# A change to a kernel

A Trainium2 kernel in Tile for eight cores. Each change is traced through the code before it is run; then its result is given, and at the end why.

## The inputs

From the reference program:

~~~python
D_MODEL = 1024
BATCH = 1
SEQ = 1024
DEPTH = 2
HEAD_DIM = 64
SWA_HEADS = 8
SWA_KV_HEADS = 2
SWA_WINDOW = 128
SWA_BLOCK = SWA_WINDOW
RWKV_HEADS = 8
RWKV_DIM = RWKV_HEADS * HEAD_DIM
RWKV_W_LORA = 64
RWKV_A_LORA = 64
RWKV_G_LORA = 128
RWKV_GN_EPS = 64e-5
NSA_HEADS = 16
NSA_KV_HEADS = 4
CMP_LEN = 32
CMP_STRIDE = 16
CMP_HIDDEN = 256
SEL_LEN = 64
N_SEL = 8
NSA_WINDOW = 256
NSA_QBLOCK = 64
N_BRANCH = 3
D_FF = 2816
CONV_WIDTH = 3
NORM_EPS = 1e-6
N_EVEN = (DEPTH + 1) // 2
N_ODD = DEPTH // 2
SWA_Q_COLS = SWA_HEADS * HEAD_DIM
SWA_KV_COLS = SWA_KV_HEADS * HEAD_DIM
SWA_COLS = SWA_Q_COLS + 2 * SWA_KV_COLS
RWKV_SPLITS = (RWKV_DIM, RWKV_DIM, RWKV_DIM, RWKV_W_LORA, RWKV_A_LORA, RWKV_G_LORA)
RWKV_COLS = sum(RWKV_SPLITS)
HY_COLS = SWA_COLS + RWKV_COLS
HY_OUT = SWA_Q_COLS + RWKV_DIM
NSA_KV_COLS = NSA_KV_HEADS * HEAD_DIM
NSA_SPLITS = (NSA_HEADS * HEAD_DIM,) + (NSA_KV_COLS,) * 6 + (NSA_HEADS * N_BRANCH,)
NSA_COLS = sum(NSA_SPLITS)
~~~

The reference program's inputs, by name, type and shape, before any split over the cores:

~~~text
x: bfloat16 [1, 1024, 1024]
mix_pre_g: bfloat16 [2, 1024]
mix_post_g: bfloat16 [2, 1024]
ffn_pre_g: bfloat16 [2, 1024]
ffn_post_g: bfloat16 [2, 1024]
hy_w_in: bfloat16 [1, 1024, 2560]
hy_w_out: bfloat16 [1, 1024, 1024]
swa_sinks: bfloat16 [1, 8]
rwkv_mu: bfloat16 [1, 1792]
rwkv_w0: bfloat16 [1, 512]
rwkv_w2: bfloat16 [1, 64, 512]
rwkv_a0: bfloat16 [1, 512]
rwkv_a2: bfloat16 [1, 64, 512]
rwkv_g2: bfloat16 [1, 128, 512]
rwkv_k_k: bfloat16 [1, 512]
rwkv_k_a: bfloat16 [1, 512]
rwkv_r_k: bfloat16 [1, 8, 64]
rwkv_ln_g: bfloat16 [1, 512]
rwkv_ln_b: bfloat16 [1, 512]
nsa_w_in: bfloat16 [1, 1024, 2608]
nsa_w_out: bfloat16 [1, 1024, 1024]
nsa_cmp_pos_k: bfloat16 [1, 32, 64]
nsa_cmp_w1_k: bfloat16 [1, 32, 64, 256]
nsa_cmp_w2_k: bfloat16 [1, 256, 64]
nsa_cmp_pos_v: bfloat16 [1, 32, 64]
nsa_cmp_w1_v: bfloat16 [1, 32, 64, 256]
nsa_cmp_w2_v: bfloat16 [1, 256, 64]
ffn_w_up: bfloat16 [2, 1024, 5632]
ffn_conv_w: bfloat16 [2, 3, 2816]
ffn_conv_b: bfloat16 [2, 2816]
ffn_w_down: bfloat16 [2, 2816, 1024]
~~~

## The kernel

This version passes the check below. Parts that the changes do not touch are left out, as marked.

~~~python
import numpy as np
import ml_dtypes
from concourse import mybir
import concourse.bass as bass
from concourse.kernels.custom_comms import mesh
BF = mybir.dt.bfloat16
F32 = mybir.dt.float32
I32 = mybir.dt.int32
ACT = mybir.ActivationFunctionType
ALU = mybir.AluOpType
AX = mybir.AxisListType.X
GROUPS = [list(range(8))]
ds = bass.ds
NEG = -1e30
SELV = 3e38
def input_shard_spec():
    return {"x": (None, ("core_a", "core_b", "hbm"), None)}
def _bf(a):
    return np.asarray(a, np.float32).astype(ml_dtypes.bfloat16)
def _tables():
    t = {}
    t["ident"] = _bf(np.eye(128))
# ... lines 23 to 39 left out
    t["mlow"] = _bf(np.tile((same & (s > u)).astype(np.float32), (1, 4)))
    sc = np.ones((128, 512), np.float32)
# ... lines 42 to 122 left out
def kernel(tc, ins, outs):
    nc = tc.nc
    V, S, G, PE, SY = nc.vector, nc.scalar, nc.gpsimd, nc.tensor, nc.sync
# ... lines 126 to 128 left out
    par = ppe % 2
    with tc.sbuf_pool(name="st", bufs=1) as st, tc.sbuf_pool(name="w1", bufs=1) as wp, \
            tc.sbuf_pool(name="tmp", bufs=2) as tp, \
            tc.psum_pool(name="pb", bufs=4) as pb, tc.psum_pool(name="pd", bufs=2) as pd:
        def PB(shape, dt=F32):
            return pb.tile(shape, dt, tag="b", name="psb")
        def PD(shape, dt=F32):
            return pd.tile(shape, dt, tag="d", name="psd")
        def load_const(n, dt, pre=None, parts=None):
            a = tabs[n]
            src = a[:, :] if pre is None else a[ds(pre, 1)].rearrange("o p f -> p (o f)")
            t = st.tile([src.shape[0], src.shape[1]], dt, name="c_" + n)
            SY.dma_start(out=t[:], in_=src)
            return t
        def mm(out, l, r, a=True, z=True):
            return PE.matmul(out, l, r, start=a, stop=z)
        x = st.tile([128, 1024], F32, name="xres")
        xb = tp.tile([128, 1024], BF, name="xb", tag="b2k", bufs=4)
        SY.dma_start(out=xb[:], in_=ins["x"][0])
        def row_bc(ap, n, name, pool=tp, tag=None):
            t = pool.tile([128, n], BF, name=name, tag=tag or name)
            SY.dma_start(out=t[:], in_=ap.to_broadcast([128, n]) if False else ap.partition_broadcast(128))
            return t
        def grow(nm, l):
            return row_bc(ins[nm][l], 1024, "grow", wp, tag="gpre" if "pre" in nm else "gpost")
        g_mix_pre = grow("mix_pre_g", 0)
        ident = load_const("ident", BF)
        w_in = wp.tile([128, 8, 652], BF, tag="w_up", name="w_in")
        hw = ins["hy_w_in"][0].rearrange("(n p) c -> p n c", p=128)
        g4 = pid // 4
        for o, src in ((0, 768 + pid * 64), (64, 1280 + pid * 64), (128, 640 + g4 * 64), (192, 1792 + pid * 64),
                       (256, pid * 64), (320, 512 + g4 * 64)):
            SY.dma_start(out=w_in[:, :, o:o + 64], in_=hw[:, :, ds(src, 64)])
        SY.dma_start(out=w_in[:, :, 384:640], in_=hw[:, :, 2304:2560])
        NCOL = 24
        cb16 = st.tile([128, NCOL], BF, name="cb16")
        V.memset(cb16[:], 0.0)
        def col(c, p0, src, n):
            SY.dma_start(out=cb16[p0:p0 + n, c:c + 1], in_=src.rearrange("(p o) -> p o", o=1))
        mu = ins["rwkv_mu"][0]
# ... lines 169 to 179 left out
        SY.dma_start(out=cb16[:, 9:10], in_=ins["swa_sinks"][0][ds(pid, 1)].partition_broadcast(128))
        cols = st.tile([128, NCOL], F32, name="cols")
        V.tensor_copy(cols[:], cb16[:])
        omu = st.tile([128, 4], F32, name="omu")
        V.tensor_scalar(out=omu[:], in0=cols[:, 0:4], scalar1=-1.0, scalar2=1.0, op0=ALU.mult, op1=ALU.add)
        half = st.tile([128, 2], F32, name="half")
        V.tensor_scalar(out=half[:], in0=cols[:, 4:6], scalar1=0.5, scalar2=None, op0=ALU.mult)
        oka = st.tile([128, 1], F32, name="oka")
        V.tensor_scalar(out=oka[:], in0=cols[:, 7:8], scalar1=-1.0, scalar2=1.0, op0=ALU.mult, op1=ALU.add)
        sink = cols[:, 9:10]
        w2a = st.tile([128, 64], BF, name="w2a")
        SY.dma_start(out=w2a[0:64, :], in_=ins["rwkv_w2"][0][:, ds(pid * 64, 64)])
        SY.dma_start(out=w2a[64:128, :], in_=ins["rwkv_a2"][0][:, ds(pid * 64, 64)])
        g2 = st.tile([128, 64], BF, name="g2")
        SY.dma_start(out=g2[:], in_=ins["rwkv_g2"][0][:, ds(pid * 64, 64)])
# ... lines 195 to 203 left out
        def sync_after(inst, dep):
            tc.add_manual_dep(inst.ins, dep.ins.name,
                              mybir.DependencyInfo(mybir.DependencyClass.Sync, mybir.DependencyReason.DATA),
                              reason="bulk load order")
        def load_wout(src, split, deps=None):
            t = wp.tile([128, 8, 1024], BF, tag="w_out", name="w_out")
            if split:
                for e in range(2):
                    SY.dma_start(out=t[64 * e:64 * e + 64, :, :],
                                 in_=src[512 * e:512 * e + 512, :].rearrange("(n p) c -> p n c", p=64))
            else:
                d = SY.dma_start(out=t[:], in_=src.rearrange("(n p) c -> p n c", p=128))
                if deps is not None:
                    deps.append(d)
            return t
        def load_dn(l, i, deps=None):
            dn = ins["ffn_w_down"][l].rearrange("(r q) c -> q r c", r=8)
            n = 128 if i < 2 else 96
            t = wp.tile([128, 8, 1024], BF, tag="w_out" if i == 2 else "w_dn%d" % i, name="w_dn%d" % i)
            d = SY.dma_start(out=t[0:n], in_=dn[128 * i:128 * i + n])
            if deps is not None:
                deps.append(d)
            return t
        def load_ffn(l, deps=None):
            d = {}
            wd = [load_dn(l, 0, deps), load_dn(l, 1, deps)]
            up = ins["ffn_w_up"][l].rearrange("(n p) c -> p n c", p=128)
            wu = wp.tile([128, 8, 704], BF, tag="w_up", name="w_up")
            SY.dma_start(out=wu[:, :, 0:352], in_=up[:, :, ds(pid * 352, 352)])
            SY.dma_start(out=wu[:, :, 352:704], in_=up[:, :, ds(2816 + pid * 352, 352)])
            cv16 = wp.tile([128, 3, 4], BF, tag="cv16", name="cv16")
            cv = wp.tile([128, 3, 4], F32, tag="cv", name="cv")
            V.memset(cv16[:], 0.0)
            for i in range(3):
                n = 128 if i < 2 else 96
                SY.dma_start(out=cv16[0:n, i, 0:3],
                             in_=ins["ffn_conv_w"][l][:, ds(pid * 352 + 128 * i, n)].rearrange("j p -> p j"))
                SY.dma_start(out=cv16[0:n, i, 3:4],
                             in_=ins["ffn_conv_b"][l][ds(pid * 352 + 128 * i, n)].rearrange("(p o) -> p o", o=1))
            V.tensor_copy(cv[:], cv16[:])
            wd.append(load_dn(l, 2, None))
            d.update(wu=wu, cv=cv, wd=wd, post=lambda: grow("ffn_post_g", l))
            return d
        g_mix_post = grow("mix_post_g", 0)
        w_out = load_wout(ins["hy_w_out"][0], True)
        ffn = load_ffn(0)
        V.tensor_copy(x[:], xb[:])
        ss0 = st.tile([128, 2], F32, name="ss0")
        def rsqrt(v, n):
            ti = tp.tile([128, 8], I32, name="rs_i")
            y = tp.tile([128, 3, 8], F32, name="rs_y")
            a = tp.tile([128, 2, 8], F32, name="rs_a")
            V.tensor_scalar(out=ti[:, :n], in0=v.bitcast(I32), scalar1=1, scalar2=None, op0=ALU.logical_shift_right)
            V.tensor_scalar(out=y[:, 0, :n].bitcast(I32), in0=ti[:, :n], scalar1=-1.0, scalar2=1597463007.0,
                            op0=ALU.mult, op1=ALU.add)
            for m, c in enumerate((3.0, 12.0)):
                V.tensor_tensor(out=a[:, 0, :n], in0=y[:, m, :n], in1=y[:, m, :n], op=ALU.mult)
                V.tensor_tensor(out=a[:, 1, :n], in0=a[:, 0, :n], in1=v, op=ALU.mult)
                V.scalar_tensor_tensor(out=y[:, m + 1, :n], in0=a[:, 1, :n], scalar=c, in1=y[:, m, :n],
                                       op0=ALU.subtract, op1=ALU.mult)
            return y[:, 2, :n]
        def rsqrt1(ss):
            v = tp.tile([128, 1], F32, name="q_v")
            h = tp.tile([128, 1], F32, name="q_h")
            V.tensor_scalar(out=h[:], in0=ss[:, 0:1], scalar1=0.25, scalar2=256e-6, op0=ALU.mult, op1=ALU.add)
            V.scalar_tensor_tensor(out=v[:], in0=ss[:, 1:2], scalar=0.25, in1=h[:], op0=ALU.mult, op1=ALU.add)
            ti = tp.tile([128, 1], I32, name="q_i")
            y = tp.tile([128, 3], F32, name="q_y")
            a = tp.tile([128, 2], F32, name="q_a")
            V.tensor_scalar(out=ti[:], in0=v[:].bitcast(I32), scalar1=1, scalar2=None, op0=ALU.logical_shift_right)
            V.tensor_scalar(out=y[:, 0:1].bitcast(I32), in0=ti[:], scalar1=-1.0, scalar2=1597463007.0,
                            op0=ALU.mult, op1=ALU.add)
            for n, c in enumerate((3.0, 12.0)):
                V.scalar_tensor_tensor(out=a[:, n:n + 1], in0=y[:, n:n + 1], scalar=v[:], in1=y[:, n:n + 1],
                                       op0=ALU.mult, op1=ALU.mult)
                V.scalar_tensor_tensor(out=y[:, n + 1:n + 2], in0=a[:, n:n + 1], scalar=c, in1=y[:, n:n + 1],
                                       op0=ALU.subtract, op1=ALU.mult)
            return y[:, 2:3]
        def halves(ss, src, ns=(0, 1)):
            for n in ns:
                junk = tp.tile([128, 512], BF, name="junk")
                S.activation(junk[:], src(n), ACT.Square, accum_out=ss[:, n:n + 1])
        def H(t, n):
            return t[:, 512 * n:512 * n + 512]
        def gather_h(g, ss=None):
            if ss is None:
                ss = tp.tile([128, 2], F32, name="ss")
                halves(ss, lambda n: H(x, n))
            xg = tp.tile([128, 1024], BF, name="xg", tag="b2k", bufs=4)
            r = rsqrt1(ss)
            V.tensor_tensor(out=H(xg, 0), in0=H(x, 0), in1=H(g, 0), op=ALU.mult)
            G.tensor_tensor(out=H(xg, 1), in0=H(x, 1), in1=H(g, 1), op=ALU.mult)
            dg = tp.tile([128, 128], BF, name="dg")
            V.tensor_scalar(out=dg[:], in0=ident[:], scalar1=r, scalar2=None, op0=ALU.mult)
            out = []
            for n in range(2):
                pt = PB([128, 4, 128])
                for k in range(4):
                    mm(pt[:, k, :], xg[:, 512 * n + 128 * k:512 * n + 128 * k + 128], dg[:])
                mine = tp.tile([128, 4, 128], BF, name="mine")
                if n == 0:
                    V.tensor_copy(mine[:], pt[:])
                else:
                    S.activation(mine[:], pt[:], ACT.Copy)
                hT = wp.tile([128, 8, 4, 128], BF, tag="hT%d" % n, name="hT%d" % n)
                mesh.tile_mesh_allgather_device(tc, hT[:], mine[:], "R p k t -> S p R k t", replica_groups=GROUPS)
                out.append(hT)
            return out
        def post_add(pm, g, want=True):
            ss = tp.tile([128, 2], F32, name="ss")
            mg = tp.tile([128, 1024], F32, name="mg", tag="f4k")
            halves(ss, lambda n: pm[:, n, :])
            for n in range(2):
                V.tensor_tensor(out=H(mg, n), in0=pm[:, n, :], in1=H(g, n), op=ALU.mult)
            r = rsqrt1(ss)
            s2 = tp.tile([128, 2], F32, name="ss") if want else None
            for n in range(2):
                V.scalar_tensor_tensor(out=H(x, n), in0=H(mg, n), scalar=r, in1=H(x, n), op0=ALU.mult, op1=ALU.add)
                if want:
                    halves(s2, lambda _: H(x, n), (n,))
            return s2
        def fl(t):
            return t[:].rearrange("p a b -> p (a b)")
        def proj(ps, w, c0, m, hT, part=None):
            for kh in ((0, 1) if part is None else (part,)):
                for hf in range(2):
                    for k in range(4):
                        mm(ps[0:m, hf, :], w[:, 4 * kh + k, c0:c0 + m], hT[kh][:, 4 * hf:4 * hf + 4, k, :],
                           kh + k == 0, kh == 1 and k == 3)
        def proj2(w, hT, c0, c1, m=128):
            ps = [PD([128, 2, 512]), PD([128, 2, 512])]
            for part in range(2):
                for p_, c in zip(ps, (c0, c1)):
                    proj(p_, w, c, m, hT, part)
            return ps
        def layer0(hT):
            with tc.sbuf_pool(name="l0", bufs=1) as L, tc.sbuf_pool(name="l0t", bufs=2) as lt:
                TAGS = dict(thw="u1", Lx="u1", Apa="u1", tha="u2", Apb="u2", ld="u3", ATa="u3", Lc="u4", ATb="u4",
                            lo="u5", Xa="u5", vT="u6", Xb="u6")
                def T(shape, name, dt=BF):
                    return L.tile(shape, dt, name=name, tag=TAGS.get(name, name))
                ps, ps_lo = proj2(w_in, hT, 0, 384)
                t1 = tp.tile([128, 1024], F32, name="t1", tag="f4k")
                S.activation(t1[:], fl(ps), ACT.Copy, scale=omu[:, 0:1])
                r = T([128, 512], "r")
                k = T([128, 512], "k")
                for dst, a in ((r, 0), (k, 64)):
                    V.scalar_tensor_tensor(out=dst[0:64, 1:512], in0=fl(ps)[a:a + 64, 0:511], scalar=cols[a:a + 64, 0:1],
                                           in1=t1[a:a + 64, 1:512], op0=ALU.mult, op1=ALU.add)
# ... lines 353 to 356 left out
                def shifted(c0, ci, name, ps=None):
                    if ps is None:
                        ps = PD([128, 2, 512])
                        proj(ps, w_in, c0, 128, hT)
                    t1 = tp.tile([128, 1024], F32, name="t1", tag="f4k")
                    S.activation(t1[:], fl(ps), ACT.Copy, scale=omu[:, ci:ci + 1])
                    o = T([128, 1024], name)
                    V.scalar_tensor_tensor(out=o[:, 1:1024], in0=fl(ps)[:, 0:1023], scalar=cols[:, ci:ci + 1],
                                           in1=t1[:, 1:1024], op0=ALU.mult, op1=ALU.add)
                    V.tensor_copy(o[:, 0:1], t1[:, 0:1])
                    return o
# ... lines 368 to 386 left out
                EP = T([128, 512], "EP")
                S.activation(EP[:], Lc[:], ACT.Exp)
                EN = T([128, 512], "EN")
                S.activation(EN[:], Lc[:], ACT.Exp, scale=-1.0)
                EX = T([128, 512], "EX")
                S.activation(EX[:], Lx[:], ACT.Exp)
                EC = T([128, 8], "EC", F32)
# ... lines 394 to 422 left out
                AR = T([128, 4, 2, 128], "AR")
# ... lines 424 to 449 left out
                AM = T([128, 8, 512], "AM")
                Ap = [T([128, 8, 128], "Apa"), T([128, 8, 128], "Apb")]
                ApT = [T([128, 8, 128], "ATa"), T([128, 8, 128], "ATb")]
                X = [T([128, 8, 128], "Xa"), T([128, 8, 128], "Xb")]
# ... lines 454 to 514 left out
                X = X[xi]
                MT = T([64, 2, 8, 64], "MT")
# ... lines 517 to 527 left out
                RT = T([64, 8, 128], "RT")
# ... lines 529 to 554 left out
                O = T([128, 8, 128], "O")
                for h in range(2):
# ... lines 557 to 564 left out
                    mean = lt.tile([128, 4], F32, name="mean")
                    V.reduce_sum(mean[:], py[:], axis=AX)
                    V.tensor_scalar(out=mean[:], in0=mean[:], scalar1=1.0 / 64, scalar2=None, op0=ALU.mult)
                    yc = lt.tile([128, 4, 64], F32, name="yc")
                    bc = lambda a: a.rearrange("p (c o) -> p c o", o=1).to_broadcast([128, 4, 64])
                    V.tensor_tensor(out=yc[:], in0=py[:], in1=bc(mean[:]), op=ALU.subtract)
                    ysq = lt.tile([128, 4, 64], F32, name="ysq")
                    S.activation(ysq[:], yc[:], ACT.Square)
                    var = lt.tile([128, 4], F32, name="var")
# ... lines 574 to 579 left out
                    vb = lt.tile([128, 4, 64], F32, name="vb")
# ... lines 581 to 613 left out
                for a in range(2):
# ... lines 615 to 618 left out
                    PT = lt.tile([128, 8, 128], BF, name="swaPT")
# ... lines 620 to 623 left out
                    for b in range(4):
                        i = 4 * a + b
                        if i > 0:
                            mm(pO[:, i, :], PT[:, 2 * b, :], Vt[:, i - 1, 0:64], True, False)
                        mm(pO[:, i, :], PT[:, 2 * b + 1, :], Vt[:, i, 0:64], i == 0, True)
                V.tensor_tensor(out=O[:, :, 0:64], in0=pO[:],
                                in1=rec[:].rearrange("p (c o) -> p c o", o=1).to_broadcast([128, 8, 64]), op=ALU.mult)
                pt = PB([128, 8, 128], BF)
                for i in range(8):
                    PE.transpose(pt[:, i, :], O[:, i, :], ident[:])
                os_ = tp.tile([128, 8, 128], BF, name="os_", tag="b2k", bufs=4)
                V.tensor_copy(os_[:, 0:4], pt[:, 0:4])
                S.activation(os_[:, 4:8], pt[:, 4:8], ACT.Copy)
                orc = tp.tile([128, 8, 128], BF, name="orc", tag="b2k", bufs=4)
                mesh.tile_mesh_alltoall_device(tc, orc[:], os_[:], replica_groups=GROUPS)
                pm = PD([128, 2, 512])
                for n in range(2):
                    for kk in range(8):
                        mm(pm[:, n, :], orc[:, kk, :], w_out[:, kk, 512 * n:512 * n + 512], kk == 0, kk == 7)
                return post_add(pm, g_mix_post)
        def ffn_layer(f, g, ss, want=True):
            hT = gather_h(g, ss)
            wu, cv, wd = f["wu"], f["cv"], f["wd"]
            recs = []
            for i in range(3):
                m = 128 if i < 2 else 96
                if i == 0:
                    pg, pv = proj2(wu, hT, 0, 352)
                else:
                    pg = PD([128, 2, 512])
                    proj(pg, wu, 128 * i, m, hT)
                c1 = tp.tile([128, 1024], F32, name="c1", tag="f4k")
                S.activation(c1[0:m], fl(pg)[0:m], ACT.Identity, scale=cv[0:m, i, 2:3], bias=cv[0:m, i, 3:4])
                V.scalar_tensor_tensor(out=c1[0:m, 1:1024], in0=fl(pg)[0:m, 0:1023], scalar=cv[0:m, i, 1:2],
                                       in1=c1[0:m, 1:1024], op0=ALU.mult, op1=ALU.add)
                V.scalar_tensor_tensor(out=c1[0:m, 2:1024], in0=fl(pg)[0:m, 0:1022], scalar=cv[0:m, i, 0:1],
                                       in1=c1[0:m, 2:1024], op0=ALU.mult, op1=ALU.add)
                ge = tp.tile([128, 1024], BF, name="ge", tag="b2k", bufs=4)
                S.activation(ge[0:m], c1[0:m], ACT.Gelu_apprx_tanh)
                if i > 0:
                    pv = PD([128, 2, 512])
                    proj(pv, wu, 352 + 128 * i, m, hT)
                ac = tp.tile([128, 8, 128], BF, name="ac", tag="b2k", bufs=4)
                V.tensor_tensor(out=ac[0:m].rearrange("p a b -> p (a b)"), in0=fl(pv)[0:m], in1=ge[0:m], op=ALU.mult)
                rc = tp.tile([128, 8, 128], BF, name="rc", tag="rc%d" % i, bufs=1)
                mesh.tile_mesh_alltoall_device(tc, rc[0:m], ac[0:m], replica_groups=GROUPS)
                recs.append(rc)
            pm = PD([128, 2, 512])
            def dn(i, kk, n):
                m = 128 if i < 2 else 96
                return mm(pm[:, n, :], recs[i][0:m, kk, :], wd[i][0:m, kk, 512 * n:512 * n + 512],
                          i == 0 and kk == 0, i == 2 and kk == 7)
            for i in range(2):
                for kk in range(8):
                    for n in range(2):
                        dn(i, kk, n)
            for n in range(2):
                for kk in range(8):
                    last = dn(2, kk, n)
            return post_add(pm, f["post"](), want), last
        halves(ss0, lambda n: H(xb, n))
        hT = gather_h(g_mix_pre, ss0)
        ss = layer0(hT)
        ss, last = ffn_layer(ffn, grow("ffn_pre_g", 0), ss)
        g_mix_pre = grow("mix_pre_g", 1)
        nw = wp.tile([128, 8, 652], BF, tag="w_up", name="w_in")
        nsw = ins["nsa_w_in"][0].rearrange("(n p) c -> p n c", p=128)
        gq = pid // 2
        nd = SY.dma_start(out=nw[:, :, 0:256], in_=nsw[:, :, ds(gq * 256, 256)])
        sync_after(nd, last)
        for j, o in enumerate((1024, 1280, 1536, 2048, 1792, 2304)):
            SY.dma_start(out=nw[:, :, 256 + 64 * j:320 + 64 * j], in_=nsw[:, :, ds(o + gq * 64, 64)])
        SY.dma_start(out=nw[:, :, 640:652], in_=nsw[:, :, ds(2560 + gq * 12, 12)])
        with tc.sbuf_pool(name="l1", bufs=1) as L, tc.sbuf_pool(name="l1t", bufs=2) as np1:
            def T(shape, name, dt=BF):
                return L.tile(shape, dt, name=name)
            def LC(n, dt, pre=None, rows=None, dst=None):
                a = tabs[n]
                src = a[:, :] if pre is None else a[ds(pre, 1)].rearrange("o p f -> p (o f)")
                if dst is None:
                    t = T([src.shape[0], src.shape[1]], "c_" + n, dt)
                    dst = t[:]
                else:
                    t = None
                SY.dma_start(out=dst, in_=src)
                return t
            parS = pid % 2
            Q = T([128, 4, 4, 128], "Q")
            ksT = T([128, 1024], "ksT")
            kwT = T([75, 1280], "kwT")
            kcT = T([74, 64], "kcT")
            LC("qcon", BF, gq, dst=Q[64:128].rearrange("p a b c -> p (a b c)"))
            LC("kcon", BF, dst=ksT[64:128, :])
            LC("kwcon", BF, dst=kwT[64:75, :])
            LC("kccon", BF, dst=kcT[64:74, :])
            tri = LC("tri", BF, parS)
            triT = LC("triT", BF, parS)
# ... lines 721 to 732 left out
            for nm in ("k", "v"):
                w1 = T([128, 16, 256], "cw1" + nm)
                SY.dma_start(out=w1[:], in_=ins["nsa_cmp_w1_" + nm][0].rearrange("(m l) d f -> (l d) m f", l=2))
                w2 = T([128, 2, 64], "cw2" + nm)
                SY.dma_start(out=w2[:], in_=ins["nsa_cmp_w2_" + nm][0].rearrange("(a p) d -> p a d", p=128))
                po = T([128, 16], "cpo" + nm)
                pa = ins["nsa_cmp_pos_" + nm][0].rearrange("(m l) d -> l d m", l=2)
                for l in range(2):
                    SY.dma_start(out=po[64 * l:64 * l + 64, :], in_=pa[l])
                w1s.append(w1)
                w2s.append(w2)
                poss.append(po)
            pbias = T([128, 4], "pbias", F32)
            pp_ = PB([128, 4])
# ... lines 747 to 752 left out
            hT = gather_h(g_mix_pre, ss)
            hTd = [t[:].rearrange("p (i w) k t -> p w i k t", w=2) for t in hT]
            ps, ps2 = proj2(nw, hT, 256, 384)
            kc2 = [T([128, 1024], "kc2"), T([128, 1024], "vc2")]
            for a in range(2):
                sr = fl(ps)[64 * a:64 * a + 64, :]
                first = V.tensor_copy(kc2[a][0:64, :], sr)
                S.activation(kc2[a][64:128, 0:1023], sr[:, 1:1024], ACT.Copy)
            g_mix_post = grow("mix_post_g", 1)
            with_dep = []
            w_out = load_wout(ins["nsa_w_out"][0], False, with_dep)
            ffn = load_ffn(1, with_dep)
            for d in with_dep:
                sync_after(d, first)
            V.tensor_copy(ksT[0:64, :], fl(ps2)[0:64, :])
            S.activation(kwT[0:64, 256:1280], fl(ps2)[64:128, :], ACT.Copy)
            for m in range(2):
                pq = PB([128, 512])
                for k in range(8):
                    mm(pq[:], nw[:, k, 128 * m:128 * m + 128], hTd[k // 4][:, ds(par, 1), :, k % 4, :], k == 0, k == 7)
                for e in range(2):
                    dst = Q[0:64, :, 2 * m + e, :]
                    src = pq[64 * e:64 * e + 64, :].rearrange("p (i t) -> p i t", i=4)
                    if e == 0:
                        V.tensor_scalar(out=dst, in0=src, scalar1=0.125, scalar2=None, op0=ALU.mult)
                    else:
                        S.activation(dst, src, ACT.Copy, scale=0.125)
            vcm = T([64, 64], "vcm")
            for a in range(2):
# ... lines 782 to 787 left out
                for fh in range(2):
                    S.activation(hd[:, fh, :], ph[:, fh, :], ACT.Gelu_apprx_tanh, bias=pbias[:, 2 * a + fh:2 * a + fh + 1])
                po = PB([64, 64])
                for fh in range(2):
                    if a == 0:
                        mm(po[:, 0:63], w2s[0][:, fh, :], hd[:, fh, :], fh == 0, fh == 1)
                    else:
                        mm(po[0:63, :], hd[:, fh, :], w2s[1][:, fh, :], fh == 0, fh == 1)
                if a == 0:
                    V.tensor_copy(kcT[0:64, 0:63], po[:, 0:63])
                else:
                    V.tensor_copy(vcm[0:63, :], po[0:63, :])
            pg = PB([128, 4, 12])
            for i in range(4):
                for k in range(8):
                    mm(pg[:, i, :], hTd[k // 4][:, ds(par, 1), i, k % 4, :], nw[:, k, 640:652], k == 0, k == 7)
            gate = T([128, 4, 12], "gate", F32)
            S.activation(gate[:], pg[:], ACT.Tanh, scale=0.5)
            V.tensor_scalar(out=gate[:], in0=gate[:], scalar1=0.5, scalar2=0.5, op0=ALU.mult, op1=ALU.add)
            ps = PD([128, 2, 512])
            proj(ps, nw, 512, 128, hT)
            vv = T([128, 1024], "vv")
            V.tensor_copy(vv[:, 0:512], ps[:, 0, :])
            S.activation(vv[:, 512:1024], ps[:, 1, :], ACT.Copy)
            VS = T([128, 8, 65], "VS")
            VW = T([128, 10, 65], "VW")
# ... lines 814 to 825 left out
            NM = [T([128, 32], "NM%d" % i) for i in range(4)]
            NW = [T([128, 4], "NW%d" % i) for i in range(4)]
            def cmp_branch(i):
# ... lines 829 to 832 left out
                nm = np1.tile([128, 4], F32, name="cnm")
                V.reduce_max(nm[:], pc[:], axis=AX)
                V.tensor_scalar(out=nm[:], in0=nm[:], scalar1=-1e20, scalar2=None, op0=ALU.max)
                e4 = np1.tile([128, 4, 64], F32, name="e4")
                V.tensor_tensor(out=e4[:], in0=pc[:], in1=b4(nm[:]), op=ALU.subtract)
                S.activation(e4[:], e4[:], ACT.Exp)
                sm = np1.tile([128, 4], F32, name="csm")
# ... lines 840 to 842 left out
                pnb = np1.tile([128, 4, 64], BF, name="pnb")
                G.tensor_tensor(out=pnb[:], in0=e4[:], in1=b4(sm[:]), op=ALU.mult)
                e5 = np1.tile([128, 4, 64], F32, name="e5")
                V.tensor_tensor(out=e5[:], in0=e4[:], in1=b4(sm[:]), op=ALU.mult)
                pgs = np1.tile([128, 65], F32, name="pgs")
                V.memset(pgs[:, 0:1], 0.0)
                V.reduce_sum(pgs[:, 1:65], e5[:].rearrange("p r c -> p c r"), axis=AX)
                imp = np1.tile([128, 16], F32, name="imp")
                imb = np1.tile([128, 16], F32, name="imb")
# ... lines 852 to 855 left out
                m8 = np1.tile([128, 8], F32, name="m8")
# ... lines 857 to 867 left out
                pcs = np1.tile([64, 4, 128], BF, name="pcs")
# ... lines 869 to 872 left out
                oacc = np1.tile([128, 4, 64], F32, name="oacc", bufs=4)
# ... lines 874 to 888 left out
            def win_max(i):
                mx = np1.tile([128, 4], F32, name="wmx")
                for a in range(2):
                    pS = PD([128, 2, 512])
                    for b in range(2):
                        mm(pS[:, b, 0:384], Q[0:75, i, 2 * a + b, :], kwT[0:75, ds(par * 128 + 256 * i, 384)], True, False)
                        mm(pS[:, b, 0:384], ident[:], wm[:], False, True)
                    V.reduce_max(mx[:, 2 * a:2 * a + 2], pS[:, :, 0:384], axis=AX)
                V.tensor_scalar(out=NW[i][:], in0=mx[:], scalar1=-1.0, scalar2=None, op0=ALU.mult)
                put_max(i, 2)
            def sel_max(i):
                nk = 256 * (i + 1)
                hp = 2 if nk <= 512 else 1
                mx = np1.tile([128, 4], F32, name="smx")
# ... lines 903 to 919 left out
            def soft_pv(i, kind):
# ... lines 921 to 924 left out
                for b in range(nb):
# ... lines 926 to 938 left out
                    P = np1.tile([128, 4, 128], BF, name="Pexp", bufs=4)
# ... lines 940 to 943 left out
                sc = np1.tile([128, 4], F32, name="sc%d" % kind)
                V.reciprocal(sc[:], po[:, :, 64])
                V.tensor_tensor(out=sc[:], in0=sc[:], in1=gi[i][:, kind, :], op=ALU.mult)
                ot = np1.tile([128, 4, 64], F32, name="ot%d" % kind)
                V.tensor_tensor(out=ot[:], in0=po[:, :, 0:64], in1=b4(sc[:]), op=ALU.mult)
                return ot
            def finish(i, osl):
                ob = np1.tile([128, 256], BF, name="ob")
                V.tensor_tensor(out=ob[:].rearrange("p (a b) -> p a b", b=64), in0=oaccs[i][:], in1=osl[:], op=ALU.add)
                pot = PB([128, 2, 128], BF)
                for m in range(2):
                    PE.transpose(pot[:, m, :], ob[:, 128 * m:128 * m + 128], ident[:])
                for w in range(2):
                    V.tensor_copy(osd[:, 2 * i + w], pot[:])
# ... lines 958 to 963 left out
            for i in range(4):
                ow = soft_pv(i, 2)
                G.tensor_tensor(out=oaccs[i][:], in0=oaccs[i][:], in1=ow[:], op=ALU.add)
                if i < 3:
                    win_max(i + 1)
# ... lines 969 to 973 left out
            orv = T([128, 8, 2, 128], "orv")
            mesh.tile_mesh_alltoall_device(tc, orv[:].rearrange("p s a b -> p s (a b)"),
                                           osd[:].rearrange("p s a b -> p s (a b)"), replica_groups=GROUPS)
            pm = PD([128, 2, 512])
            orw = orv[:].rearrange("p (g w) a b -> p w g a b", w=2)
            for n in range(2):
                for kk in range(8):
                    mm(pm[:, n, :], orw[:, ds(par, 1), kk // 2, kk % 2, :], w_out[:, kk, 512 * n:512 * n + 512],
                       kk == 0, kk == 7)
            ss = post_add(pm, g_mix_post)
        ffn_layer(ffn, grow("ffn_pre_g", 1), ss, False)
        xo = tp.tile([128, 1024], BF, name="xo", tag="b2k", bufs=4)
        V.tensor_copy(xo[:], x[:])
        xa = wp.tile([128, 8, 1024], BF, tag="w_out", name="xa")
        mesh.tile_mesh_allgather_device(tc, xa[:], xo[:], "R p d -> S p R d", replica_groups=GROUPS)
        SY.dma_start(out=outs[0][0].rearrange("(r p) d -> p r d", p=128), in_=xa[:])
~~~

## The check

Each version is built for the chip and then run in the instruction-level simulator with its race detector on. The run must end, and the outputs must be finite and agree with the reference within bounds. A version can fail by a data race, a semaphore race, a deadlock, NaN or inf, wrong values, a read of memory that it has not written, or a refusal by the build. The simulator fills memory that was never written with NaN and refuses most reads of bytes that still belong to an earlier tile. Tile gives a tile its slot at its first write; tiles of one tag take their slots in the order in which the code first writes them, while other ready work may be reordered; a deadlock over slots is found when the kernel is built.

## Change 1, to the kernel above

~~~diff
--- before.py
+++ after.py
@@ -241,14 +241,18 @@
                 SY.dma_start(out=cv16[0:n, i, 3:4],
                              in_=ins["ffn_conv_b"][l][ds(pid * 352 + 128 * i, n)].rearrange("(p o) -> p o", o=1))
             V.tensor_copy(cv[:], cv16[:])
-            wd.append(load_dn(l, 2, None))
-            d.update(wu=wu, cv=cv, wd=wd, post=lambda: grow("ffn_post_g", l))
+            late = []
+            wd.append(load_dn(l, 2, late))
+            d.update(wu=wu, cv=cv, wd=wd, late=late)
             return d
         g_mix_post = grow("mix_post_g", 0)
         w_out = load_wout(ins["hy_w_out"][0], True)
         ffn = load_ffn(0)
         V.tensor_copy(x[:], xb[:])
-        ss0 = st.tile([128, 2], F32, name="ss0")
+        eps = st.tile([128, 1], F32, name="eps")
+        V.memset(eps[:], 1e-6)
+        one = st.tile([128, 1], F32, name="one")
+        V.memset(one[:], 1.0)
         def rsqrt(v, n):
             ti = tp.tile([128, 8], I32, name="rs_i")
             y = tp.tile([128, 3, 8], F32, name="rs_y")
@@ -262,77 +266,115 @@
                 V.scalar_tensor_tensor(out=y[:, m + 1, :n], in0=a[:, 1, :n], scalar=c, in1=y[:, m, :n],
                                        op0=ALU.subtract, op1=ALU.mult)
             return y[:, 2, :n]
-        def rsqrt1(ss):
-            v = tp.tile([128, 1], F32, name="q_v")
-            h = tp.tile([128, 1], F32, name="q_h")
-            V.tensor_scalar(out=h[:], in0=ss[:, 0:1], scalar1=0.25, scalar2=256e-6, op0=ALU.mult, op1=ALU.add)
-            V.scalar_tensor_tensor(out=v[:], in0=ss[:, 1:2], scalar=0.25, in1=h[:], op0=ALU.mult, op1=ALU.add)
-            ti = tp.tile([128, 1], I32, name="q_i")
-            y = tp.tile([128, 3], F32, name="q_y")
-            a = tp.tile([128, 2], F32, name="q_a")
-            V.tensor_scalar(out=ti[:], in0=v[:].bitcast(I32), scalar1=1, scalar2=None, op0=ALU.logical_shift_right)
-            V.tensor_scalar(out=y[:, 0:1].bitcast(I32), in0=ti[:], scalar1=-1.0, scalar2=1597463007.0,
-                            op0=ALU.mult, op1=ALU.add)
-            for n, c in enumerate((3.0, 12.0)):
-                V.scalar_tensor_tensor(out=a[:, n:n + 1], in0=y[:, n:n + 1], scalar=v[:], in1=y[:, n:n + 1],
-                                       op0=ALU.mult, op1=ALU.mult)
-                V.scalar_tensor_tensor(out=y[:, n + 1:n + 2], in0=a[:, n:n + 1], scalar=c, in1=y[:, n:n + 1],
-                                       op0=ALU.subtract, op1=ALU.mult)
-            return y[:, 2:3]
         def halves(ss, src, ns=(0, 1)):
             for n in ns:
                 junk = tp.tile([128, 512], BF, name="junk")
                 S.activation(junk[:], src(n), ACT.Square, accum_out=ss[:, n:n + 1])
         def H(t, n):
             return t[:, 512 * n:512 * n + 512]
-        def gather_h(g, ss=None):
-            if ss is None:
-                ss = tp.tile([128, 2], F32, name="ss")
-                halves(ss, lambda n: H(x, n))
-            xg = tp.tile([128, 1024], BF, name="xg", tag="b2k", bufs=4)
-            r = rsqrt1(ss)
-            V.tensor_tensor(out=H(xg, 0), in0=H(x, 0), in1=H(g, 0), op=ALU.mult)
-            G.tensor_tensor(out=H(xg, 1), in0=H(x, 1), in1=H(g, 1), op=ALU.mult)
-            dg = tp.tile([128, 128], BF, name="dg")
-            V.tensor_scalar(out=dg[:], in0=ident[:], scalar1=r, scalar2=None, op0=ALU.mult)
-            out = []
+        def table(func, dep):
+            d = tp.tile([128, 1], F32, name="dmy")
+            n = dep.shape[0]
+            S.activation(d[0:n], dep, func, scale=0.0, bias=one[0:n])
+        def inv_rms(src, bias):
+            l = tp.tile([128, 1], F32, name="q_l")
+            r = tp.tile([128, 1], F32, name="q_r")
+            S.activation(l[:], src, ACT.Ln, scale=1.0 / 1024, bias=bias)
+            S.activation(r[:], l[:], ACT.Exp, scale=-0.5)
+            return r
+        def prep(g, src=None):
+            src = x if src is None else src
+            ss = tp.tile([128, 2], F32, name="ssA")
+            halves(ss, lambda n: H(src, n))
+            A = tp.tile([128, 1], F32, name="sA")
+            V.tensor_tensor(out=A[:], in0=ss[:, 0:1], in1=ss[:, 1:2], op=ALU.add)
+            xg = tp.tile([128, 1024], BF, name="xg", tag="xg", bufs=1)
+            for n in range(2):
+                (V if src is not x else G).tensor_tensor(out=H(xg, n), in0=H(src, n), in1=H(g, n), op=ALU.mult)
+            return A, xg
+        def warm(n, dep):
+            pw = PB([128, 512])
+            for _ in range(n):
+                mm(pw[:], ident[:], dep)
+        def spread(srcs, nwarm=8):
+            mine = tp.tile([128, 8, 128], BF, name="mine", bufs=1)
             for n in range(2):
                 pt = PB([128, 4, 128])
                 for k in range(4):
-                    mm(pt[:, k, :], xg[:, 512 * n + 128 * k:512 * n + 128 * k + 128], dg[:])
-                mine = tp.tile([128, 4, 128], BF, name="mine")
+                    for j, (t, dg) in enumerate(srcs):
+                        mm(pt[:, k, :], t[:, 512 * n + 128 * k:512 * n + 128 * k + 128], dg[:], j == 0, j == len(srcs) - 1)
+                V.tensor_copy(mine[:, 4 * n:4 * n + 2], pt[:, 0:2])
+                S.activation(mine[:, 4 * n + 2:4 * n + 4], pt[:, 2:4], ACT.Copy)
+            if nwarm:
+                warm(nwarm, mine[:, 4:8, :])
+            hT = [wp.tile([128, 8, 2, 128], BF, tag="hT%d" % c, name="hT%d" % c) for c in range(4)]
+            with tc.collective(replica_groups=GROUPS, shared_outs=[t[:] for t in hT], sems=4) as cc:
+                incs = [cc.remote_dma_broadcast_einops(hT[c][:], mine[:, 2 * c:2 * c + 2], remote_sem=cc.sems[c],
+                                                       repeat="R p k t -> S p R k t") for c in range(4)]
+                for c in range(4):
+                    cc.wait_inc(cc.sems[c], incs[c], acquire=[hT[c][:]])
+            return hT
+        def diag(r, r2=None):
+            dg = tp.tile([128, 128], BF, name="dg")
+            if r2 is None:
+                V.tensor_scalar(out=dg[:], in0=ident[:], scalar1=r[:], scalar2=None, op0=ALU.mult)
+            else:
+                V.tensor_scalar(out=dg[:], in0=ident[:], scalar1=r[:], scalar2=r2[:], op0=ALU.mult, op1=ALU.mult)
+            return dg
+        def gather_first(pre):
+            A, xg = pre
+            r = inv_rms(A[:], eps[:])
+            table(ACT.Tanh, r[:])
+            return spread([(xg, diag(r))])
+        def cross(pm, g_post, pre, g_next, func):
+            mg = tp.tile([128, 1024], F32, name="mg", tag="f4k")
+            ss = tp.tile([128, 2], F32, name="ss")
+            if g_next is not None:
+                A, xg = pre
+                mgg = tp.tile([128, 1024], BF, name="mgg", tag="b2k", bufs=4)
+                sb = tp.tile([128, 2], F32, name="sb")
+                sc = tp.tile([128, 2], F32, name="sc")
+            h = tp.tile([128, 1], F32, name="q_h")
+            for n in range(2):
+                halves(ss, lambda _: pm[n][:], (n,))
+                V.tensor_tensor(out=H(mg, n), in0=pm[n][:], in1=H(g_post, n), op=ALU.mult)
                 if n == 0:
-                    V.tensor_copy(mine[:], pt[:])
+                    V.tensor_scalar(out=h[:], in0=ss[:, 0:1], scalar1=1.0 / 1024, scalar2=1e-6, op0=ALU.mult, op1=ALU.add)
                 else:
-                    S.activation(mine[:], pt[:], ACT.Copy)
-                hT = wp.tile([128, 8, 4, 128], BF, tag="hT%d" % n, name="hT%d" % n)
-                mesh.tile_mesh_allgather_device(tc, hT[:], mine[:], "R p k t -> S p R k t", replica_groups=GROUPS)
-                out.append(hT)
-            return out
-        def post_add(pm, g, want=True):
-            ss = tp.tile([128, 2], F32, name="ss")
-            mg = tp.tile([128, 1024], F32, name="mg", tag="f4k")
-            halves(ss, lambda n: pm[:, n, :])
+                    r1 = inv_rms(ss[:, 1:2], h[:])
+                if g_next is not None:
+                    halves(sc, lambda _: H(mg, n), (n,))
+                    jk = tp.tile([128, 512], BF, name="junkv")
+                    V.scalar_tensor_tensor(out=jk[:], in0=H(mg, n), scalar=2.0, in1=H(x, n), op0=ALU.mult, op1=ALU.mult,
+                                           accum_out=sb[:, n:n + 1])
+                    if n == 0:
+                        V.tensor_tensor(out=H(mgg, n), in0=H(mg, n), in1=H(g_next, n), op=ALU.mult)
+            if g_next is None:
+                return mg, r1
+            t = tp.tile([128, 4], F32, name="q_t")
+            V.tensor_tensor(out=t[:, 0:1], in0=sb[:, 0:1], in1=sb[:, 1:2], op=ALU.add)
+            V.tensor_tensor(out=t[:, 1:2], in0=sc[:, 0:1], in1=sc[:, 1:2], op=ALU.add)
+            V.tensor_scalar(out=t[:, 2:3], in0=t[:, 1:2], scalar1=r1[:], scalar2=t[:, 0:1], op0=ALU.mult, op1=ALU.add)
+            V.tensor_scalar(out=t[:, 3:4], in0=t[:, 2:3], scalar1=r1[:], scalar2=A[:], op0=ALU.mult, op1=ALU.add)
+            r2 = inv_rms(t[:, 3:4], eps[:])
+            V.tensor_tensor(out=H(mgg, 1), in0=H(mg, 1), in1=H(g_next, 1), op=ALU.mult)
+            if func is not None:
+                table(func, r2[:])
+            hT = spread([(xg, diag(r2)), (mgg, diag(r2, r1))])
             for n in range(2):
-                V.tensor_tensor(out=H(mg, n), in0=pm[:, n, :], in1=H(g, n), op=ALU.mult)
-            r = rsqrt1(ss)
-            s2 = tp.tile([128, 2], F32, name="ss") if want else None
-            for n in range(2):
-                V.scalar_tensor_tensor(out=H(x, n), in0=H(mg, n), scalar=r, in1=H(x, n), op0=ALU.mult, op1=ALU.add)
-                if want:
-                    halves(s2, lambda _: H(x, n), (n,))
-            return s2
+                V.scalar_tensor_tensor(out=H(x, n), in0=H(mg, n), scalar=r1[:], in1=H(x, n), op0=ALU.mult, op1=ALU.add)
+            return hT
         def fl(t):
             return t[:].rearrange("p a b -> p (a b)")
         def proj(ps, w, c0, m, hT, part=None):
-            for kh in ((0, 1) if part is None else (part,)):
+            for c in (range(4) if part is None else (part,)):
                 for hf in range(2):
-                    for k in range(4):
-                        mm(ps[0:m, hf, :], w[:, 4 * kh + k, c0:c0 + m], hT[kh][:, 4 * hf:4 * hf + 4, k, :],
-                           kh + k == 0, kh == 1 and k == 3)
+                    for k in range(2):
+                        mm(ps[0:m, hf, :], w[:, 2 * c + k, c0:c0 + m], hT[c][:, 4 * hf:4 * hf + 4, k, :],
+                           c + k == 0, c == 3 and k == 1)
         def proj2(w, hT, c0, c1, m=128):
             ps = [PD([128, 2, 512]), PD([128, 2, 512])]
-            for part in range(2):
+            for part in range(4):
                 for p_, c in zip(ps, (c0, c1)):
                     proj(p_, w, c, m, hT, part)
             return ps
@@ -636,13 +678,13 @@
                 S.activation(os_[:, 4:8], pt[:, 4:8], ACT.Copy)
                 orc = tp.tile([128, 8, 128], BF, name="orc", tag="b2k", bufs=4)
                 mesh.tile_mesh_alltoall_device(tc, orc[:], os_[:], replica_groups=GROUPS)
-                pm = PD([128, 2, 512])
+                table(ACT.Ln, es[:, 0:1])
+                pm = [PB([128, 512]), PB([128, 512])]
                 for n in range(2):
                     for kk in range(8):
-                        mm(pm[:, n, :], orc[:, kk, :], w_out[:, kk, 512 * n:512 * n + 512], kk == 0, kk == 7)
-                return post_add(pm, g_mix_post)
-        def ffn_layer(f, g, ss, want=True):
-            hT = gather_h(g, ss)
+                        mm(pm[n][:], orc[:, kk, :], w_out[:, kk, 512 * n:512 * n + 512], kk == 0, kk == 7)
+                return pm
+        def ffn_layer(f, hT):
             wu, cv, wd = f["wu"], f["cv"], f["wd"]
             recs = []
             for i in range(3):
@@ -653,11 +695,13 @@
                     pg = PD([128, 2, 512])
                     proj(pg, wu, 128 * i, m, hT)
                 c1 = tp.tile([128, 1024], F32, name="c1", tag="f4k")
-                S.activation(c1[0:m], fl(pg)[0:m], ACT.Identity, scale=cv[0:m, i, 2:3], bias=cv[0:m, i, 3:4])
+                ev = S.activation(c1[0:m], fl(pg)[0:m], ACT.Identity, scale=cv[0:m, i, 2:3], bias=cv[0:m, i, 3:4])
                 V.scalar_tensor_tensor(out=c1[0:m, 1:1024], in0=fl(pg)[0:m, 0:1023], scalar=cv[0:m, i, 1:2],
                                        in1=c1[0:m, 1:1024], op0=ALU.mult, op1=ALU.add)
                 V.scalar_tensor_tensor(out=c1[0:m, 2:1024], in0=fl(pg)[0:m, 0:1022], scalar=cv[0:m, i, 0:1],
                                        in1=c1[0:m, 2:1024], op0=ALU.mult, op1=ALU.add)
+                if i == 0:
+                    first = ev
                 ge = tp.tile([128, 1024], BF, name="ge", tag="b2k", bufs=4)
                 S.activation(ge[0:m], c1[0:m], ACT.Gelu_apprx_tanh)
                 if i > 0:
@@ -668,10 +712,11 @@
                 rc = tp.tile([128, 8, 128], BF, name="rc", tag="rc%d" % i, bufs=1)
                 mesh.tile_mesh_alltoall_device(tc, rc[0:m], ac[0:m], replica_groups=GROUPS)
                 recs.append(rc)
-            pm = PD([128, 2, 512])
+            table(ACT.Ln, ge[0:96, 0:1])
+            pm = [PB([128, 512]), PB([128, 512])]
             def dn(i, kk, n):
                 m = 128 if i < 2 else 96
-                return mm(pm[:, n, :], recs[i][0:m, kk, :], wd[i][0:m, kk, 512 * n:512 * n + 512],
+                return mm(pm[n][:], recs[i][0:m, kk, :], wd[i][0:m, kk, 512 * n:512 * n + 512],
                           i == 0 and kk == 0, i == 2 and kk == 7)
             for i in range(2):
                 for kk in range(8):
@@ -680,12 +725,18 @@
             for n in range(2):
                 for kk in range(8):
                     last = dn(2, kk, n)
-            return post_add(pm, f["post"](), want), last
-        halves(ss0, lambda n: H(xb, n))
-        hT = gather_h(g_mix_pre, ss0)
-        ss = layer0(hT)
-        ss, last = ffn_layer(ffn, grow("ffn_pre_g", 0), ss)
-        g_mix_pre = grow("mix_pre_g", 1)
+            return pm, last, first
+        hT = gather_first(prep(g_mix_pre, xb))
+        g_next = grow("ffn_pre_g", 0)
+        pre = prep(g_next)
+        pm = layer0(hT)
+        hT = cross(pm, g_mix_post, pre, g_next, ACT.Gelu_apprx_tanh)
+        g_post = grow("ffn_post_g", 0)
+        g_next = grow("mix_pre_g", 1)
+        pre = prep(g_next)
+        pm, last, early = ffn_layer(ffn, hT)
+        for d in ffn["late"]:
+            sync_after(d, early)
         nw = wp.tile([128, 8, 652], BF, tag="w_up", name="w_in")
         nsw = ins["nsa_w_in"][0].rearrange("(n p) c -> p n c", p=128)
         gq = pid // 2
@@ -705,8 +756,10 @@
                     dst = t[:]
                 else:
                     t = None
-                SY.dma_start(out=dst, in_=src)
+                late(SY.dma_start(out=dst, in_=src))
                 return t
+            def late(d):
+                sync_after(d, early)
             parS = pid % 2
             Q = T([128, 4, 4, 128], "Q")
             ksT = T([128, 1024], "ksT")
@@ -732,13 +785,13 @@
             w1s, w2s, poss = [], [], []
             for nm in ("k", "v"):
                 w1 = T([128, 16, 256], "cw1" + nm)
-                SY.dma_start(out=w1[:], in_=ins["nsa_cmp_w1_" + nm][0].rearrange("(m l) d f -> (l d) m f", l=2))
+                late(SY.dma_start(out=w1[:], in_=ins["nsa_cmp_w1_" + nm][0].rearrange("(m l) d f -> (l d) m f", l=2)))
                 w2 = T([128, 2, 64], "cw2" + nm)
-                SY.dma_start(out=w2[:], in_=ins["nsa_cmp_w2_" + nm][0].rearrange("(a p) d -> p a d", p=128))
+                late(SY.dma_start(out=w2[:], in_=ins["nsa_cmp_w2_" + nm][0].rearrange("(a p) d -> p a d", p=128)))
                 po = T([128, 16], "cpo" + nm)
                 pa = ins["nsa_cmp_pos_" + nm][0].rearrange("(m l) d -> l d m", l=2)
                 for l in range(2):
-                    SY.dma_start(out=po[64 * l:64 * l + 64, :], in_=pa[l])
+                    late(SY.dma_start(out=po[64 * l:64 * l + 64, :], in_=pa[l]))
                 w1s.append(w1)
                 w2s.append(w2)
                 poss.append(po)
@@ -750,7 +803,7 @@
                         mm(pp_[:, 2 * a + fh:2 * a + fh + 1], w1s[a][:, m, 128 * fh:128 * fh + 128], poss[a][:, m:m + 1],
                            m == 0, m == 15)
             V.tensor_copy(pbias[:], pp_[:])
-            hT = gather_h(g_mix_pre, ss)
+            hT = cross(pm, g_post, pre, g_next, ACT.Gelu_apprx_tanh)
             hTd = [t[:].rearrange("p (i w) k t -> p w i k t", w=2) for t in hT]
             ps, ps2 = proj2(nw, hT, 256, 384)
             kc2 = [T([128, 1024], "kc2"), T([128, 1024], "vc2")]
@@ -760,6 +813,8 @@
                 S.activation(kc2[a][64:128, 0:1023], sr[:, 1:1024], ACT.Copy)
             g_mix_post = grow("mix_post_g", 1)
             with_dep = []
+            g_next = grow("ffn_pre_g", 1)
+            pre = prep(g_next)
             w_out = load_wout(ins["nsa_w_out"][0], False, with_dep)
             ffn = load_ffn(1, with_dep)
             for d in with_dep:
@@ -769,7 +824,7 @@
             for m in range(2):
                 pq = PB([128, 512])
                 for k in range(8):
-                    mm(pq[:], nw[:, k, 128 * m:128 * m + 128], hTd[k // 4][:, ds(par, 1), :, k % 4, :], k == 0, k == 7)
+                    mm(pq[:], nw[:, k, 128 * m:128 * m + 128], hTd[k // 2][:, ds(par, 1), :, k % 2, :], k == 0, k == 7)
                 for e in range(2):
                     dst = Q[0:64, :, 2 * m + e, :]
                     src = pq[64 * e:64 * e + 64, :].rearrange("p (i t) -> p i t", i=4)
@@ -800,7 +855,7 @@
             pg = PB([128, 4, 12])
             for i in range(4):
                 for k in range(8):
-                    mm(pg[:, i, :], hTd[k // 4][:, ds(par, 1), i, k % 4, :], nw[:, k, 640:652], k == 0, k == 7)
+                    mm(pg[:, i, :], hTd[k // 2][:, ds(par, 1), i, k % 2, :], nw[:, k, 640:652], k == 0, k == 7)
             gate = T([128, 4, 12], "gate", F32)
             S.activation(gate[:], pg[:], ACT.Tanh, scale=0.5)
             V.tensor_scalar(out=gate[:], in0=gate[:], scalar1=0.5, scalar2=0.5, op0=ALU.mult, op1=ALU.add)
@@ -974,16 +1029,21 @@
             orv = T([128, 8, 2, 128], "orv")
             mesh.tile_mesh_alltoall_device(tc, orv[:].rearrange("p s a b -> p s (a b)"),
                                            osd[:].rearrange("p s a b -> p s (a b)"), replica_groups=GROUPS)
-            pm = PD([128, 2, 512])
+            pm = [PB([128, 512]), PB([128, 512])]
             orw = orv[:].rearrange("p (g w) a b -> p w g a b", w=2)
             for n in range(2):
                 for kk in range(8):
-                    mm(pm[:, n, :], orw[:, ds(par, 1), kk // 2, kk % 2, :], w_out[:, kk, 512 * n:512 * n + 512],
+                    mm(pm[n][:], orw[:, ds(par, 1), kk // 2, kk % 2, :], w_out[:, kk, 512 * n:512 * n + 512],
                        kk == 0, kk == 7)
-            ss = post_add(pm, g_mix_post)
-        ffn_layer(ffn, grow("ffn_pre_g", 1), ss, False)
+            hT = cross(pm, g_mix_post, pre, g_next, ACT.Gelu_apprx_tanh)
+        g_post = grow("ffn_post_g", 1)
+        pm, last, early = ffn_layer(ffn, hT)
+        for d in ffn["late"]:
+            sync_after(d, early)
+        mg, r1 = cross(pm, g_post, None, None, None)
         xo = tp.tile([128, 1024], BF, name="xo", tag="b2k", bufs=4)
-        V.tensor_copy(xo[:], x[:])
+        for n in range(2):
+            V.scalar_tensor_tensor(out=H(xo, n), in0=H(mg, n), scalar=r1[:], in1=H(x, n), op0=ALU.mult, op1=ALU.add)
         xa = wp.tile([128, 8, 1024], BF, tag="w_out", name="xa")
         mesh.tile_mesh_allgather_device(tc, xa[:], xo[:], "R p d -> S p R d", replica_groups=GROUPS)
         SY.dma_start(out=outs[0][0].rearrange("(r p) d -> p r d", p=128), in_=xa[:])
~~~

### Trace

**Step 1. Hunks in order.**
- `load_ffn`: collects the third down-weight DMA (tag `w_out`) in `late`; `post` goes away.
- `ss0` gives way to `eps` and `one`, each [128,1] F32.
- `rsqrt1`, `gather_h` and `post_add` go. `table`, `inv_rms`, `prep`, `warm`, `spread`, `diag`, `gather_first` and `cross` come. New tags include `xg` (1 slot), `mine` (1 slot), `junkv` and small columns; `hT0` to `hT3` are [128,8,2,128].
- `proj` and `proj2` run over four parts.
- `layer0` and `ffn_layer` put `pm` in two PB banks and add `table(ACT.Ln, ...)`; `ffn_layer` returns `first`.
- Main sequence: `prep` before each block, `cross` after it, and `sync_after(d, early)`.
- Layer 1: constant loads pass through `late`; `hTd[k // 2]`; `pm` in PB; the last `cross` feeds `xo`.

**Step 2. Can the added edge on the late down weights close a cycle?** `d` fills `w_dn2` under tag `w_out`, and now follows `early`, the first Identity activation of `ffn_layer`, which is traced later than `d`. The activation needs `pg`, hence `wu`, `cv` and `hT`; none of them reads `w_dn2`. The first reader is `dn(2, kk, n)`, after `early`. In layer 0 the slot's earlier holder is the first `w_out`, read by the `pm` matmuls before `cross`, which precede `early` anyway. In layer 1 it is `w_out` of `nsa_w_out`, last read before `cross`; the order is the same. Other SY loads do not need `d`'s data. Dependencies are scheduled when the context closes, so a forward edge can be honoured; whether `add_manual_dep` refuses one is not visible. No cycle in the data.

**Step 3. The constant loads.** `LC` calls `late`, which is defined after `LC` but before `LC("qcon", ...)`. At that time `early` is bound by `pm, last, early = ffn_layer(ffn, hT)`. `pp_` then waits on weights that wait on an activation already earlier in the dataflow. Closed.

**Step 4. The four-part gather.** `spread` writes `mine[:, 4n:4n+2]` on V and `mine[:, 4n+2:4n+4]` on S. For n=0 this is indices 0..3, for n=1 indices 4..7: all eight are written. Part c sends `mine[:, 2c:2c+2]`: c=0 gives 0,1; c=1 gives 2,3; c=3 gives 6,7. `proj` uses `w[:, 2 * c + k]` with `hT[c][:, ..., k, :]`: c=0,k=0 row block 0; c=1,k=1 block 3; c=3,k=1 block 7. Start is only c+k=0, stop only c=3,k=1; each hf has its own 2 KiB bank. `proj2` alternates parts between two PD tiles, so groups stay in separate banks. `hTd[k // 2]` with `k % 2`: k=0 gives (0,0), k=5 gives (2,1), k=7 gives (3,1). Right.

**Step 5. Is each `hT` acquired before it is read?** Each part has `cc.sems[c]` and its own `wait_inc(cc.sems[c], incs[c], acquire=[hT[c][:]])`. No two parts share a semaphore, so one part's increments cannot satisfy another part's wait. Reuse of an `hT` slot on a remote core rests on `shared_outs`, whose internals are not printed; the same holds for the send's release of the single `mine` slot.

**Step 6. Two-source accumulation in one bank.** For each k, `mm(pt[:, k, :], ...)` runs j=0 with start and j=1 without. The Trainium skill's PSUM page states that a first matmul clears bits over the whole bank on its quadrants. Could k=1's start fall between k=0's pair, since `mgg` is later than `xg`? All eight write one tile in one bank from one engine, and Tile keeps such pairs in queue order. Sequence: k0j0, k0j1, k1j0, and so on. A finished k0 loses only bits, not data. Closed.

**Step 7. The algebra.** `mg` is pm times `g_post`. `sb` sums 2·mg·x, `sc` sums mg², `A` is the sum of x². t2 = sc·r1 + sb, t3 = t2·r1 + A, which equals the sum of (x + r1·mg)². `inv_rms` takes Ln(t3/1024 + 1e-6), then Exp(−0.5·). For r1, `h` holds ss0/1024 + 1e-6 and Ln adds ss1/1024. The transposed result is xg·r2 + mgg·r2·r1, matching the normalised row times `g_next`. `x` is updated after `sb` has read it. The accumulator of `scalar_tensor_tensor` is assumed to be a sum; the Trainium skill does not say which operation the builder gives it.

**Step 8. First writes and lifetimes.** `mgg` half 0 is written in the loop under `if n == 0`, half 1 before `spread`. `prep` for the FFN of layer 0 reads `x`, already copied from `xb`. Later `prep` calls follow `cross` in trace, so they read the updated `x`. `gpre` with one slot: mix_pre 0, ffn_pre 0, mix_pre 1, ffn_pre 1; each last use is in the preceding `cross` (or the first `prep`), before the next `grow`. `gpost` follows the same pattern. The single `xg` slot is freed by `spread` before the next `prep` writes it. `A` has two slots, and two are alive at most.

**Step 9. PSUM slots.** pb has four banks and pd two slots of two: eight in all. After layer 0's FFN, two `pm` banks are live while `pp_` takes a third; `pp_` is freed by `pbias`. In `cross`, `pt` takes two, and `pw` can use a `pm` bank, whose readers all come earlier in the dataflow. `pw` has no reader and is released after its matmuls. No circular wait.

**Step 10. Legality.** G in `prep` touches only `x`, `g` and `xg`, all SBUF. Each V operation has at most one PSUM input: `pm[n]` with `g_post` in SBUF. S and V reads of `pm[n]` and `pt` share banks, and Tile serialises them. Pointer scalars `r2`, `r1`, `t[:, 0:1]` and `A` are all F32. `table(ACT.Ln, ge[0:96, 0:1])` reads rows written for m=96, with `d[0:96]` and `one[0:96]`. `es` is made in lines left out; its name and shape cannot be confirmed. If finite, scale 0 gives Ln(1)=0, and `dmy` is never consumed.

**Step 11. Space and the end.** `hT` stays at 16 KiB. `mine` stays at 2 KiB. `xg` and `junkv` add about 4 KiB together, plus small columns; the total cannot be formed from the printed lines. The last `cross` returns `mg, r1` before using `pre`, and `xo` = mg·r1 + x covers both halves.

**Step 12. Weighing.** No printed line yields a fault. The riskiest new access is the remote write into four `hT` parts, closed by the per-part `wait_inc(..., acquire=...)`; next come the forward edge and the accumulating `scalar_tensor_tensor`, both resting on the builder. The forecast is that the version passes.

Verdict before the run: it passes the check (chance of passing: 77 in 100).

### Result

The version passed the check.

## Why change 1 passed

A near version read memory that it had not written, or went out of bounds:

~~~text
concourse.bass_interp.WorkerFailure: Worker process crashed during simulation: 1 (exit code 1), 2 (exit code 1), 3 (exit code 1), 4 (exit code 1), 5 (exit code 1), 6 (exit code 1), 7 (exit code 1), 8 (exit code 1)
Worker 1 raised RuntimeError: Attempt to read data for sbuf tensor ge_1395 (id: 178) accessed memory that's potentially conflicting with
- ge_1314 (line 704, id: 170)
(The other workers' errors are in this exception's `raised`, and on stderr.)
~~~

From that version to this one:

~~~diff
--- before.py
+++ after.py
@@ -275,5 +275,6 @@
         def table(func, dep):
             d = tp.tile([128, 1], F32, name="dmy")
-            S.activation(d[:], dep, func, scale=0.0, bias=one[:])
+            n = dep.shape[0]
+            S.activation(d[0:n], dep, func, scale=0.0, bias=one[0:n])
         def inv_rms(src, bias):
             l = tp.tile([128, 1], F32, name="q_l")
@@ -712,5 +713,5 @@
                 mesh.tile_mesh_alltoall_device(tc, rc[0:m], ac[0:m], replica_groups=GROUPS)
                 recs.append(rc)
-            table(ACT.Ln, ge[:, 0:1])
+            table(ACT.Ln, ge[0:96, 0:1])
             pm = [PB([128, 512]), PB([128, 512])]
             def dn(i, kk, n):
~~~

The easiest place to break was the table-warming read after the feed-forward loop. The last pass, i = 2, has m = 96, so `S.activation(ge[0:m], c1[0:m], ACT.Gelu_apprx_tanh)` writes rows 0 to 95 of the third `ge`; rows 96 to 127 are never written under that tile.

The near version called `table(ACT.Ln, ge[:, 0:1])` and so read all 128 rows. Its message refuses a read of `ge_1395` as "potentially conflicting with" `ge_1314`. The tag `b2k` has four slots, and each pass takes one `ge` and one `ac`, so the third `ge` is the fifth tile and likely takes the slot of the first `ge`, which had 128 rows. The 32 extra rows would then still belong to that tile.

The passing call is `table(ACT.Ln, ge[0:96, 0:1])`, and `n = dep.shape[0]` cuts `d` and `one` to the same 96 rows. The setting `scale=0.0` gave no cover: the operand is still read. The deciding rule is the check's own, that most reads of bytes that still belong to an earlier tile are refused, and the message shows it applied.

On a chip the extra rows would reach only `dmy`, which no printed line reads; not run.

The four-part gather holds because each part has its own semaphore, and later reads of `hT[c]` wait for its count through `acquire=[hT[c][:]]`.

The trace in hindsight. The forecast was right. Step 10 decided it: it matched `ge[0:96, 0:1]` to the rows written for m = 96, and `d[0:96]` and `one[0:96]` to them. Step 12 ranked the remote write as the riskiest new access, though the near run broke at the `ge` read. One slip: step 1 lists `mine` among the new tags, but the kernel before the change already had that tag, with two slots; nothing rested on it.

The pass settles, for this build, that the forward edge from `sync_after` is accepted, that space suffices, and that `es[:, 0:1]` is readable. It also shows the values agree within the check's bounds with the `accum_out` of `scalar_tensor_tensor` in use. Step 5 left the release of `mine` and the reuse of `hT` to unprinted internals, and step 10 left `es` to left-out lines; only the simulator speaks for these.

To carry over. When an added instruction reads a tile only to order itself or load a table, compare its partition range with the rows the last loop trip wrote, and cut its output and bias to the same range. A zero scale does not remove the read of a bf16 tile such as `ge`.
